# A change to a kernel

A Trainium2 kernel in raw Bass. Each change is traced through the code before it is run; then its result is given, and at the end why.

## The inputs

From the reference program:

~~~python
D_MODEL = 2048
BATCH = 1
SEQ = 256
DEPTH = 1
N_Q_HEADS = 16
N_KV_HEADS = 4
Q_GROUP = N_Q_HEADS // N_KV_HEADS
HEAD_DIM = 128
WINDOW = 128
BLOCK = 128
ATTN_WIDTH = N_Q_HEADS * HEAD_DIM
KV_WIDTH = N_KV_HEADS * HEAD_DIM
SSM_WIDTH = D_MODEL // 2
SSM_GROUP = 16
SSM_GROUPS = SSM_WIDTH // SSM_GROUP
SSM_STATE = 64
DT_MIN = 1e-3
DT_MAX = 1e-1
PEER_HEADS = 8
N_KEYS = 128
N_EXPERTS = N_KEYS * N_KEYS
PEER_QDIM = 256
PEER_HALF = PEER_QDIM // 2
PEER_TOPK = 16
PEER_TOKEN_BLOCK = 128
RMS_EPS = 1e-6
IN_WIDTH = ATTN_WIDTH + 2 * KV_WIDTH + SSM_WIDTH + 2 * D_MODEL
IN_SPLITS = (ATTN_WIDTH, ATTN_WIDTH + KV_WIDTH, ATTN_WIDTH + 2 * KV_WIDTH,
             ATTN_WIDTH + 2 * KV_WIDTH + SSM_WIDTH,
             ATTN_WIDTH + 2 * KV_WIDTH + SSM_WIDTH + D_MODEL)
DEPTH_2 = 2
GRID_W = 64
CTX_LEN = 256
Q_BLOCK = 128
ROPE_THETA = 10000.0
EPS = 1e-6
ALPHA = (2 * DEPTH_2) ** 0.25
BETA = (8 * DEPTH_2) ** -0.25
N_EVEN = (DEPTH_2 + 1) // 2
N_ODD = DEPTH_2 // 2
def setup_inputs(seed=0):
    out = dict(first_inputs(seed))
    for name, value in second_inputs(seed + 1).items():
        if name != "x":
            out[name + "_2"] = value
    return out
def setup_inputs(seed=0):
    import zlib
    import numpy as np
    out = dict(_drawn_inputs(seed))
    spreads = {}
    factors = {'mix_norm_g': 4.524,
     'q_norm_g': 8.0,
     'k_norm_g': 8.0,
     'attn_sink': 5.251,
     'ssm_a_re': 8.0,
     'ssm_b_re': 3.213,
     'ssm_b_im': 3.174,
     'ssm_c_re': 3.206,
     'ssm_c_im': 3.2,
     'ffn_norm_g': 3.051,
     'ctx_2': 8.0,
     'c_ctx_2': 4.546,
     'b_mod_2': 8.0,
     'a_q_norm_2': 8.0,
     'a_w_qb_2': 8.0,
     'a_kv_norm_2': 8.0,
     'a_w_kvb_2': 4.862,
     'c_w_in_2': 3.08,
     'c_q_norm_2': 8.0,
     'c_k_norm_2': 8.0,
     'c_w_out_2': 2.977}
    for name, (base, spread) in spreads.items():
        noise = np.random.default_rng([zlib.crc32(name.encode()), seed]).standard_normal(out[name].shape)
        drawn = base * np.exp(spread * noise) if base else spread * noise
        out[name] = __import__('jax').numpy.asarray(drawn.astype(out[name].dtype))
    for name, factor in factors.items():
        out[name] = (out[name] * factor).astype(out[name].dtype)
    return out
~~~

## The kernel

This version passes the check below. Parts that the changes do not touch are left out, as marked.

~~~python
from contextlib import ExitStack
import concourse.bass as bass
from concourse import mybir
import numpy as np
F32 = mybir.dt.float32
F32R = mybir.dt.float32r
U32 = mybir.dt.uint32
ALU = mybir.AluOpType
ACT = mybir.ActivationFunctionType
AX = mybir.AxisListType.X
P = 128
T = 256
D = 2048
KC = D // P
RING = 4
BLK = 16
HEADS, KVH, GROUP = 16, 4, 4
EPS = 1e-6
# ... lines 19 to 24 stand in the diff
MAGIC = 12582912.0
NEG = -1e30
LOWEST = -3.4e38
PHASES = [("u", 8), ("v", 4), ("mix", 136), ("gate", 12), ("glu", 16), ("attno", 16),
          ("wout", 16), ("wq", 16),
          ("down0", 64), ("up0", 64), ("down1", 64), ("up1", 64),
# ... lines 31 to 37 left out
G0, N0, A0 = {}, {}, {}
_g = _n = _a = 0
DENSE_AT = []
for _name, _c in PHASES:
    G0[_name], N0[_name], A0[_name] = _g, _n, _a
# ... lines 43 to 52 left out
for _name, _c in [("mix_g", 16), ("qg", 1), ("kg", 1), ("sink", 16), ("ffn_g", 16), ("ssm_re", 64),
                  ("ssm_im", 64), ("ssm_ls", 64), ("ssm_d", 8), ("cvec", 32), ("bmod", 96),
                  ("lng", 32), ("lnb", 32), ("convw", 24), ("aqn", 4), ("akvn", 4), ("cqn", 1),
                  ("ckn", 1), ("slope", 16), ("eps", 1), ("halfpi", 1), ("tab", 32)]:
    VEC[_name] = (_v, _c)
    _v += _c
NVEC = (_v + 7) // 8 * 8
CONST = {}
_v = 0
for _name, _c in [("ident", 128), ("ones", 128), ("pick", 8), ("iota", 128), ("perm_m", 128),
# ... lines 63 to 66 left out
UNROLLED = G0["down0"]
LAST = {4: G0["gate"], 5: G0["mix"] + MIX * 6 + 4, 6: G0["mix"] + MIX * 4 + 11}
SLOT, LOADS, BEFORE = [], [], []
_last, _uses = {r: -1 for r in range(7)}, {r: 0 for r in range(7)}
for _g in range(NTILES):
    _r = min((r for r in range(7) if _g < LAST.get(r, NTILES)), key=lambda r: (_last[r], r))
# ... lines 73 to 79 left out
class Tile:
    def __init__(self, phase, j, i=None, per=0, dper=None, acc=1, skip=0):
        self.i, self.gs = i, per
        self.ns = per if dper is None else dper
        g0 = G0[phase] + j + skip
# ... lines 85 to 117 left out
class Loop:
    def __init__(self, eng, times, sigs):
        self.eng, self.times, self.sigs = eng, times, sigs
    def __enter__(self):
        self.f = self.eng.Fori(0, self.times, 1)
# ... lines 123 to 132 left out
def build(nc, stream, vecs, consts, x_in, ctx_in, ssm_b, ssm_c, subkeys, out):
    es = ExitStack()
    with es:
# ... lines 136 to 159 left out
        TA = Dd + 112 * K
# ... lines 161 to 168 left out
        cs = small[:, 32:64].rearrange("p (k s) -> p k s", s=2)
# ... lines 170 to 183 left out
        _iota = CONST["iota"][0]
# ... lines 185 to 197 left out
        kt = place("kt", [P, 2, T], F32, TA)
        gp = place("gp", [P, T], F32, TA + 2 * K)
        ix = place("ix", [P, 2, 3, P], F32, TA + 3 * K)
        sv = place("sv", [P, 2, PH, TOPK], F32, TA + 6 * K)
# ... lines 202 to 210 left out
        idle = 1 - N0["up0"] % 2
        oh2 = place("oh2", [P, 2, 8, P], F32, 32 * K + idle * 8 * K)
        oh1 = place("oh1", [P, 2, 8, P], F32, 48 * K + idle * 8 * K)
        gw = place("gw", [P, 2, 8, P], F32, TA + 4 * K)
# ... lines 215 to 248 left out
        lnr = place("lnr", [P, 2, N2], F32, Dd + 114 * K)
# ... lines 250 to 253 left out
        csp = place("csp", [P, KC, 32], F32, Dd)
# ... lines 255 to 265 left out
        def md(layer, part, k, seq):
            return mods[:, layer, 16 * part + k, seq:seq + 1]
        def mdd(layer, part, k, seq):
            return mods[:, layer, bass.ds(k + 16 * part, 1), seq]
        def V(name, c=0, n=1):
            a = VEC[name][0] + c
            return vec[:, a:a + n]
        def Vd(name, c):
            return vec[:, bass.ds(c + VEC[name][0], 1)]
        def C(name, a=0, b=None):
            s, n = CONST[name]
            return cst[:, s + a:s + (n if b is None else b)]
# ... lines 278 to 281 left out
        def S(name):
            if name not in sems:
                sems[name] = es.enter_context(nc.semaphore(name))
            return sems[name]
        tile_loaded = [S(f"tile_loaded{r}") for r in range(7)]
        lo_done = [S("lo_done_pool"), S("lo_done_dve")]
        hi_done, mm_done = S("hi_done"), S("mm_done")
# ... lines 289 to 339 left out
        def of_group(n, i, s):
            return lambda c: at(n + c, i, s)
        def tokens(n, i, s, a=0, m=8):
            return slice(8 * n + a, 8 * n + a + m) if i is None else bass.ds(i * 8 * s + 8 * n + a, m)
# ... lines 344 to 346 left out
        def _(sp):
# ... lines 348 to 355 left out
            with sp.Fori(0, (NTILES - UNROLLED) // RING, 1) as i:
# ... lines 357 to 368 left out
        def _(act):
# ... lines 370 to 374 left out
            def norm_root(r, n):
                act.wait_ge(S("sum_done"), n + 4 * r)
                act.activation(rs[:, 0], bank(6, T), ACT.Sqrt, bias=V("eps"), scale=1.0 / D)\
                    .then_inc(S("root"), 1)
            def sqrt_table():
                act.activation(small[:, 8:9], V("eps"), ACT.Sqrt)
# ... lines 381 to 390 left out
            def split_hi(src, dst, ready, done, n=4, w=4, b0=0):
                for q in range(n):
                    if ready is not None:
                        act.wait_ge(ready, q + 1 + b0)
# ... lines 395 to 402 left out
            for j in range(8):
                hi_split(act, Tile("u", j).next())
                if j == 0:
                    act.activation(cs[:], V("cvec", 0, 32).rearrange("p (k s) -> p k s", s=2), ACT.Silu)\
                        .then_inc(S("cs_ready"), 1)
                    act.activation(s5w[:, 0], V("ssm_ls", 0, 64), ACT.Exp).then_inc(S("s5_act"), 1)
                if j == 2:
                    act.wait_ge(S("s5_dve"), 1)
                    act.activation(s5_r, s5w[:, 1], ACT.Exp).then_inc(S("s5_act"), 1)
# ... lines 412 to 468 left out
            def roots(g):
# ... lines 470 to 472 left out
                act.activation(rq5[:, 1:5], banks[:, 4:6, :].rearrange("p a (b t) -> p (a b) t", t=T),
                               ACT.Sqrt, bias=V("eps"), scale=1.0 / P)
                act.activation(rq5[:, 0], bank(6, T), ACT.Sqrt, bias=V("eps"), scale=1.0 / P)\
# ... lines 476 to 497 left out
            for h in range(HEADS):
                t = Tile("glu", h)
                act.wait_ge(S("negmax_ready"), h + 1)
                for b in range(2):
                    act.activation(sco[:, b], sco[:, b], ACT.Exp, bias=st[:, 2 + b:3 + b],
                                   accum_out=st[:, 4 + b:5 + b])
                act.activation(st[:, 6:8], st[:, 2:4], ACT.Exp, bias=V("sink", h)).then_inc(S("exp_done"), 1)
# ... lines 505 to 517 left out
            act.wait_ge(mm_done, G0["attno"])
# ... lines 519 to 537 left out
            act.wait_ge(mm_done, G0["wq"])
# ... lines 539 to 550 left out
            def up_act(half, a=0, b=16):
                with act.Fori(0, b - a, 1) as i:
                    for j in range(4):
                        hi_split(act, Tile(f"up{half}", j, i, 4, skip=4 * a).next())
            with act.Fori(0, SELECT, 1) as i:
                for j in range(4):
                    t = Tile("down0", j, i, 4)
# ... lines 558 to 575 stand in the diff
                return stage_end[:] if n == 31 else stage[:, n % 2]
            def gates_stage(n, i=None, s=0):
                g = of_group(n, i, s)
                act.wait_ge(S("gates_in"), g(1))
                if 2 <= n < 31 or i is not None:
                    act.wait_ge(S(f"g_stored{n % 2}"), at(16 * (n // 2), i, 8 * s))
                act.activation(staged(n).rearrange("p c t r -> p t c r"),
                               gate_banks(n)[:, :, HE:P].rearrange("p t (c r) -> p t c r", c=8), ACT.Copy)\
                    .then_inc(S("g_staged"), 1)
            def gates_store(n, i=None, s=0):
                act.wait_ge(S("g_staged"), of_group(n, i, s)(1))
                d = slice(n, n + 1) if i is None else bass.ds(i * s + n, 1)
# ... lines 588 to 594 stand in the diff
            gates_stage(1)
            gates_store(0)
            with act.Fori(0, 7, 1) as i:
                for n in range(4, 8):
                    gates_weigh(n, i, 4)
# ... lines 600 to 605 left out
            act.dma_start(C("rm"), consts[:, CONST["rm"][0]:CONST["rm"][0] + 1024]).then_inc(S("back"), 16)
            act.dma_start(C("rg"), consts[:, CONST["rg"][0]:CONST["rg"][0] + 512]).then_inc(S("back"), 16)
            up_act(0)
            act.wait_ge(mm_done, G0["down1"])
# ... lines 610 to 623 left out
            act.wait_ge(mm_done, G0["up1"])
# ... lines 625 to 628 left out
            act.wait_ge(mm_done, G0["up1"] + 16)
            for p in range(8):
                for k in (2 * p, 2 * p + 1):
                    m = act.activation(xc[:, k], xc[:, k], ACT.Identity, bias=md(0, 0, k, 1), scale=md(0, 1, k, 1))
# ... lines 633 to 636 left out
            def lat_in(b):
                act.wait_ge(S("spilled"), 8 + b + 1)
                for k in (2 * b, 2 * b + 1):
                    m = act.activation(hm[:, k], X[:, k], ACT.Identity, bias=md(0, 0, k, 0), scale=md(0, 1, k, 0))
# ... lines 641 to 658 left out
            def lat_root(f):
                act.wait_ge(S("lsum_done"), 4 * f + 4)
                act.activation(lrt[:, f], bank(6 + f), ACT.Sqrt, bias=V("eps"), scale=1.0 / 512)\
# ... lines 662 to 669 left out
            with act.Fori(0, 8, 1) as i:
# ... lines 671 to 680 left out
            with act.Fori(0, 2, 1) as i:
# ... lines 682 to 688 left out
            def m_exp(n):
                if n:
                    act.wait_ge(S("mtr_done"), n)
                for b in range(2):
                    act.wait_ge(S("mmax_ready"), 3 * n + b + 1)
                    act.activation(msc[:, b], bank(4 + b), ACT.Exp, bias=mst[:, n % 2, b:b + 1],
                                   accum_out=mst[:, n % 2, 4 + b:5 + b]).then_inc(S("mexp_done"), 1)
                act.wait_ge(S("mmax_ready"), 3 * n + 3)
                for b in range(2):
                    m_ = act.activation(msc[:, 2, b * T:(b + 1) * T], bank(6, T, b * T), ACT.Exp,
                                        bias=mst[:, n % 2, 2 + b:3 + b], accum_out=mst[:, n % 2, 6 + b:7 + b])
# ... lines 700 to 727 left out
            def act_out(name, layer, n):
                act.wait_ge(S("mixed"), 1 + layer)
                if layer:
# ... lines 731 to 733 left out
                if layer == 0:
# ... lines 735 to 737 left out
                def scaled(q):
                    if layer == 0:
                        x = XX[:, 4 * q:4 * q + 4, 0:n]
                        m = act.activation(x, x, ACT.Copy, scale=ALPHA)
                    else:
                        for k in range(4 * q, 4 * q + 4):
                            x = XX[:, k, 0:n]
                            m = act.activation(x, x, ACT.Identity, bias=V("lnb", k), scale=V("lng", k))
                    m.then_inc(S("xx_scaled"), 1)
                def square(i):
                    act.wait_ge(S("ln_cent"), 16 * layer + i + 1)
                    if i >= 4:
                        act.wait_ge(S("ln_sqadd"), 15 * layer + max(1, i - 4))
                    act.activation(lns[:, i % 4, 0:n], XX[:, i, 0:n], ACT.Square).then_inc(S("ln_sq"), 1)
                def mean(r, count):
                    act.wait_ge(S("ln_sum"), 3 * layer + r + 1)
                    act.activation(lnm[:, 0:n], bank(6, n), ACT.Copy, scale=1.0 / count).then_inc(S("ln_mean"), 1)
                for k in range(16):
                    hi_split(act, Tile(name, k).next())
                    if k < 2:
                        if layer == 0:
# ... lines 759 to 762 left out
                        mean(0, 4 * P)
                    for i in CENTER.get(k - 1, ()):
                        square(i)
                    if k == 14:
                        sqrt_table()
# ... lines 768 to 774 stand in the diff
                if k >= 4:
                    act.wait_ge(S("h2_pool") if k % 2 == 0 else S("h2_ready"), (k - 4) // 2 + 9)
                for s_ in range(2):
                    m = act.activation(hmr[:, k % 4, s_ * T:(s_ + 1) * T], XX[:, k, s_ * T:(s_ + 1) * T], ACT.Identity,
                                       bias=md(1, 0, k, s_), scale=md(1, 1, k, s_))
# ... lines 780 to 788 left out
            def k_head_act(j):
# ... lines 790 to 794 left out
                act.activation(xt(2, 2), bank(4).rearrange("p (a t) -> p a t", a=2), ACT.Sqrt, bias=V("eps"),
# ... lines 796 to 807 left out
            def q_root(h):
                act.wait_ge(S("qsum_done"), h + 1)
                act.activation(head_slot(h, ROOT), bank(4 + 2 * (h % 2), T), ACT.Sqrt, bias=V("eps"), scale=1.0 / P)\
# ... lines 811 to 827 left out
            for h in range(HEADS):
                for b in range(2):
                    act.wait_ge(S("h1max_ready"), 2 * h + b + 1)
                    act.activation(xt(2 * b, 2), bank(4 + b).rearrange("p (a t) -> p a t", a=2), ACT.Exp,
                                   bias=st[:, b:b + 1], accum_out=st[:, 4 + b:5 + b]).then_inc(S("h1exp_done"), 1)
# ... lines 833 to 841 left out
            for k in range(16):
                act.wait_ge(S("ln_done"), 16 + k + 1)
                x = XX[:, k, 0:T]
                act.activation(x, x, ACT.Identity, bias=V("lnb", 16 + k), scale=V("lng", 16 + k)).then_inc(S("out_ready"), 1)
        @block.gpsimd
        def _(pool):
# ... lines 848 to 851 left out
            def rotation(u):
# ... lines 853 to 856 left out
                A_ = lambda a: a.unsqueeze(2).to_broadcast([P, 16, 16])
                B_ = lambda a: a.unsqueeze(1).to_broadcast([P, 16, 16])
# ... lines 859 to 881 left out
            for j in range(16):
                lo_split(pool, Tile("attno", j).next(), 0)
            with pool.Fori(0, 4, 1) as i:
                for j in range(4):
                    lo_split(pool, Tile("wout", j, i, 4).next(), 0)
# ... lines 887 to 892 stand in the diff
                pool.wait_ge(mm_done, G0["up1"] + 20 + 4 * p)
                pool.tensor_tensor(h2_lo[:, c, T:], xc[:, c], h2_hi[:, c, T:].bitcast(F32), ALU.subtract)\
                    .then_inc(S("h2_pool"), 1)
            pool.wait_ge(lo_done[0], N0["mla0"] + 1)
            for hh in range(2):
                for j in range(4 - hh):
                    lo_split(pool, Tile(f"mla{hh}", j).next(), 0)
            with pool.Fori(0, 4, 1) as i:
# ... lines 901 to 908 left out
            for ph_, cnt in (("q1", 4), ("attn1", 4), ("cout", 3)):
                with pool.Fori(0, cnt, 1) as i:
# ... lines 911 to 915 left out
        def _(dve):
            chain = Sig(dve, S("dve_chain"))
            for b in range(4):
                dve.sem_inc(acc_free[b], 1)
            dve.wait_ge(S("in_ready"), 32)
            chain.link(dve.tensor_scalar(small[:, 0:1], V("qg"), float(P) ** -0.5, None, ALU.mult))
            chain.link(dve.tensor_scalar(small[:, 9:10], V("cqn"), float(P) ** -0.5, None, ALU.mult))
            lo_split(dve, Tile("u", 0), 1)
            W = lambda n: s5w[:, n]
            are, aim = V("ssm_re", 0, 64), V("ssm_im", 0, 64)
# ... lines 926 to 955 left out
            def norm(r, gain):
                dve.wait_ge(S("root"), r + 1)
# ... lines 958 to 963 left out
                for q in range(4):
                    for k in range(4 * q, 4 * q + 4):
                        m = dve.scalar_tensor_tensor(ht[:, k], X[:, k], V(gain, k), rs[:, 1], ALU.mult, ALU.mult)
# ... lines 967 to 973 left out
            TABV = V("tab", 0, 32)
            def cols(a, c0):
                return a[:, 8 * c0:8 * c0 + 8].unsqueeze(2).to_broadcast([P, 8, 32])
            def phases_dve(c0):
                if c0:
                    dve.wait_ge(S("tab_ready"), c0)
                tb = TABV.unsqueeze(1).to_broadcast([P, 8, 32])
# ... lines 981 to 1009 left out
            for j in range(8):
# ... lines 1011 to 1014 left out
                    .then_inc(acc_free[t.bank()], 1)
                if j == 0:
                    decay()
                if j == 1:
# ... lines 1019 to 1025 stand in the diff
                    dve.wait_ge(S("h_dve"), 4)
# ... lines 1027 to 1033 stand in the diff
                    coeffs_dve(0)
            dve.wait_ge(mm_done, Tile("v", 3).done())
            for tt in range(2):
                t = Tile("v", tt)
                dve.tensor_copy(v_tok[:, tt], bank(t.bank())).then_inc(acc_free[t.bank()], 1)
                dve.sem_inc(acc_free[Tile("v", 2 + tt).bank()], 1)
# ... lines 1040 to 1043 left out
            def demod(u):
# ... lines 1045 to 1048 left out
                dve.tensor_tensor(td[:], src, r[:, 0:1].to_broadcast([P, 2, T]), ALU.mult)
                if u:
                    dve.wait_ge(S("scanned"), u)
                dve.tensor_tensor(crossed, src, r[:, 1:2].to_broadcast([P, 2, T]), ALU.mult).then_inc(S("bu_free"), 1)
# ... lines 1053 to 1056 left out
            def scan(u):
                dve.wait_ge(S("td_ready"), u + 1)
                dec = s5_r[:, u:u + 1].to_broadcast([P, T])
# ... lines 1060 to 1062 left out
            def remod(u):
# ... lines 1064 to 1067 left out
                for f in range(2):
                    m = dve.tensor_tensor(turned(u, pq[u % 3][:, f]), scanned, r[:, f:f + 1].to_broadcast([P, 2, T]),
                                          ALU.mult)
                m.then_inc(S("pq_ready"), 1)
            def y_sum(c0):
# ... lines 1073 to 1075 left out
                dve.scalar_tensor_tensor(us2[:], qku[:, 20 + c0], V("ssm_d", c0), bank(6, T), ALU.mult, ALU.add)\
# ... lines 1077 to 1097 left out
            def heads_scaled(g):
                dve.wait_ge(S("root5"), g + 1)
                L(dve.reciprocal(rq5[:], rq5[:]))
                dve.scalar_tensor_tensor(qku[:, 16 + g], qku[:, 16 + g], V("kg"), rq5[:, 0], ALU.mult, ALU.mult)
# ... lines 1102 to 1104 left out
            for j in range(12):
# ... lines 1106 to 1116 left out
                if j == 10:
                    dve.wait_ge(S("mod_read"), 1)
                    for layer in range(2):
                        L(dve.tensor_tensor(mods[:, layer], mods[:, layer],
                                            V("bmod", 48 * layer, 48).unsqueeze(2).to_broadcast([P, 48, 2]), ALU.add))
# ... lines 1122 to 1130 left out
            for h in range(HEADS):
                t = Tile("glu", h)
                dve.wait_ge(S("scores_done"), h + 1)
                L(dve.scalar_tensor_tensor(sco[:].rearrange("p a t -> p (a t)"), C("nd"), V("slope", h),
                                           bank(4 + h % 2), ALU.mult, ALU.add))
                L(dve.tensor_reduce(st[:, 0:2], sco[:], AX, ALU.max))
                dve.tensor_scalar(st[:, 2:4], st[:, 0:2], V("sink", h), -1.0, ALU.max, ALU.mult)\
# ... lines 1138 to 1147 left out
                if h % 2:
# ... lines 1149 to 1152 left out
                    dve.sem_inc(acc_free[ta.bank()], 1)
                    dve.sem_inc(acc_free[t.bank()], 1)
# ... lines 1155 to 1194 left out
            def sub_top(j, tt):
# ... lines 1196 to 1198 left out
                if tt:
                    dve.sem_inc(S("sub_free"), 1)
# ... lines 1201 to 1209 left out
            io16 = C("iota", 0, TOPK).unsqueeze(1).to_broadcast([P, TOPK, TOPK])
            vals, idx = vv[:, 0, 0], ii[:, 0, 0]
            rows = lambda a: a.unsqueeze(2).to_broadcast([P, TOPK, TOPK])
            cols = lambda a: a.unsqueeze(1).to_broadcast([P, TOPK, TOPK])
# ... lines 1214 to 1220 left out
            def key_match(h, tt, f):
                L(dve.tensor_tensor(eq[:, f], rows(ii[:, 1 + f, 0]), io16, ALU.is_equal))
                L(dve.tensor_tensor(eq[:, f], eq[:, f], cols(ti[:, tt, 2 * h + f, :]), ALU.mult))
                L(dve.tensor_reduce(vv[:, 1 + f, 0], eq[:, f], AX, ALU.add))
            def second_half(h, tt):
                L(dve.max(vals[:, 8:16], flat(cand2)))
                L(dve.max_index(idx[:, 8:16], vals[:, 8:16], flat(cand2)))
                L(dve.tensor_scalar(ii[:, 1, 0], idx, 4, None, ALU.logical_shift_right))
                L(dve.tensor_scalar(ii[:, 2, 0], idx, 15, None, ALU.bitwise_and))
                L(dve.tensor_scalar(sv[:, tt, h], vals, vals[:, 0:1], None, ALU.subtract))
            def keys_found(h, tt):
                for f in range(2):
# ... lines 1233 to 1246 stand in the diff
                    sub_top(14 + n // 2, n % 2)
                elif n < 52:
                    (pair_sums, second_half, keys_found)[(n - 4) % 3]((n - 4) // 6, (n - 4) // 3 % 2)
                elif n == 53:
                    weights_found()
                if n == 51:
                    dve.sem_inc(S("sel_shifted"), 1)
                for h in (1, 0):
                    lo_split(dve, Tile("down0", n).next(), h)
            for n in range(2):
                dve.wait_ge(S("ix_turned"), n + 1)
# ... lines 1258 to 1275 stand in the diff
                dve.tensor_tensor(a, a, gate_banks(n)[:, :, 0:HE].rearrange("p t r -> p r t"), ALU.mult)\
                    .then_inc(S("gates_in"), 1)
# ... lines 1278 to 1284 stand in the diff
            scale(1)
            with dve.Fori(0, 7, 1) as i:
                for n in range(4, 8):
                    onehots(n, i, 4)
                    scale(n - 2, i, 4)
# ... lines 1290 to 1292 left out
            def up_dve(half):
                def rounded(j, i=None, skip=0):
                    e = lambda n: at(64 * half + skip + j + n, i, 4)
                    row = skip + j if i is None else i * 4 + (skip + j)
                    dve.wait_ge(mm_done, at(G0[f"up{half}"] + skip + j - 1, i, 4))
# ... lines 1298 to 1312 left out
            def spill(half, b):
                if b < 7:
                    dve.wait_ge(S("up_summed"), 7 * half + b + 1)
                else:
                    dve.wait_ge(mm_done, G0[f"up{half}"] + 64)
# ... lines 1318 to 1321 left out
            for layer in range(2):
                L(dve.tensor_scalar(mods[:, layer, 16:32], mods[:, layer, 16:32], 1.0, None, ALU.add))
# ... lines 1324 to 1349 left out
            def lat_norm(f):
                dve.wait_ge(S("lroot"), f + 1)
                L(dve.reciprocal(lrt[:, f], lrt[:, f]))
                for k in range(4):
                    L(dve.scalar_tensor_tensor(lat[:, 4 * f + k], lat[:, 4 * f + k], V("akvn" if f else "aqn", k),
                                               lrt[:, f], ALU.mult, ALU.mult))
            for j in range(9):
# ... lines 1357 to 1368 left out
                dve.sem_inc(S("lat_read"), 1)
                if j == 5:
                    lat_norm(0)
            def rotate(x, swapped, tabs, a, n, scratch):
                L(dve.tensor_tensor(scratch, swapped, C(tabs, a, a + n), ALU.mult))
                L(dve.tensor_tensor(x, x, C(tabs, 0, n), ALU.mult))
# ... lines 1375 to 1378 left out
            dve.sem_inc(S("lat_normed"), 1)
            dve.sem_inc(S("cv_done"), 1)
            with Loop(dve, 8, {chain: 6}) as i:
# ... lines 1382 to 1392 left out
                dve.sem_inc(acc_free[tc.bank()], 1)
                dve.sem_inc(acc_free[tu.bank()], 1)
# ... lines 1395 to 1402 left out
                dve.sem_inc(acc_free[tb.bank()], 1)
                dve.wait_ge(S("cvg_ready"), at(1, i, 1))
                dve.sem_inc(acc_free[tg.bank()], 1)
                L(dve.tensor_tensor(mx[:, i], cva[:], cvg[:], ALU.mult))
                dve.sem_inc(S("cv_done"), 1)
            with dve.Fori(0, 2, 1) as i:
# ... lines 1409 to 1438 left out
            for hh in range(2):
# ... lines 1440 to 1447 left out
                if hh == 0:
                    for m in range(4):
                        dve.wait_ge(S("swap_done"), m + 2)
                        rotate(qr[:, m], bank(4 + m % 2), "rm", N2, N2, mrt[:, 0])
                        dve.sem_inc(S("qr_ready"), 1)
# ... lines 1453 to 1463 left out
            dve.sem_inc(S("mixed"), 1)
# ... lines 1465 to 1469 left out
            def dve_out(name, layer, n):
                for q in range(3 * layer, 4):
                    if layer:
# ... lines 1473 to 1481 left out
                def add_centred(i):
                    dve.wait_ge(S("ln_cent"), 16 * layer + i + 1)
# ... lines 1484 to 1486 left out
                def add_square(i):
                    dve.wait_ge(S("ln_sq"), 16 * layer + i + 1)
# ... lines 1489 to 1493 left out
                    dve.wait_ge(S("ln_sqadd"), 15 * layer + i)
                for k in range(16):
                    t = Tile(name, k)
                    lo_split(dve, t.next(), 1)
                    dve.wait_ge(S("xx_scaled"), 4 * layer + k // 4 + 1)
                    dve.wait_ge(mm_done, t.done())
                    for s_ in range(n // T):
                        x = XX[:, k, s_ * T:(s_ + 1) * T]
                        m = dve.scalar_tensor_tensor(x, bank(t.bank(), T, s_ * T), md(layer, 2, k, s_), x, ALU.mult, ALU.add)
# ... lines 1503 to 1507 left out
                    if k == 3:
                        dve.sem_inc(S("ln_acc"), 1)
                    if k == 5:
                        dve.wait_ge(S("ln_mean"), 2 * layer + 1)
# ... lines 1512 to 1517 left out
                dve.sem_inc(S("ln_acc"), 1)
                add_square(15)
                dve.sem_inc(S("ln_acc"), 1)
                dve.wait_ge(S("ln_mean"), 2 * layer + 2)
                L(dve.tensor_tensor(lnr[:, 0, 0:n], lnm[:, 0:n], lnm[:, 0:n], ALU.mult))
# ... lines 1523 to 1529 stand in the diff
                    chain.inc(dve.tensor_tensor(x, x, lnm[:, 0:n], ALU.subtract))
                    return chain.now()
                def lo_odd(k):
                    dve.wait_ge(S("hm_hi"), 16 + k + 1)
                    dve.tensor_tensor(h2_lo[:, k], hmr[:, k % 4], h2_hi[:, k].bitcast(F32), ALU.subtract)\
                        .then_inc(S("h2_ready"), 1)
                ahead = shift(0)
                for k in range(16):
# ... lines 1538 to 1542 left out
                    dve.tensor_tensor(x, x, lnr[:, 1, 0:n], ALU.mult).then_inc(S("ln_done"), 1)
                    if layer == 0 and k >= 4 and k % 2 == 0:
                        lo_odd(k - 3)
                if layer == 0:
# ... lines 1547 to 1549 left out
            both = lambda name: V(name, 0, 16).unsqueeze(2).to_broadcast([P, 16, 2])
            L(dve.tensor_tensor(cs, sc, both("lnb"), ALU.mult))
            L(dve.tensor_tensor(sh, sh, cs, ALU.add))
            L(dve.tensor_tensor(sc, sc, both("lng"), ALU.mult))
            for name in ("lng", "lnb"):
                L(dve.tensor_scalar(V(name, 0, 16), V(name, 0, 16), ALPHA, None, ALU.mult))
# ... lines 1556 to 1562 left out
            def k_norm_dve(j):
                dve.wait_ge(S("kroot"), j + 1)
                L(dve.reciprocal(xt(4, 2), xt(2, 2)))
                dve.scalar_tensor_tensor(xt(6), k1[:, j, 0:T], V("ckn"), xt(4), ALU.mult, ALU.mult)\
                    .then_inc(S("kn_ready"), 1)
                L(dve.scalar_tensor_tensor(k1[:, j, T:N2], k1[:, j, T:N2], V("ckn"), xt(5), ALU.mult, ALU.mult))
                dve.wait_ge(S("kn_ready"), j + 1)
            def rope_dve(nrm, swapped, a, b, final):
                L(dve.tensor_tensor(a, swapped, C("rg", T, 2 * T), ALU.mult))
                L(dve.tensor_tensor(b, nrm, C("rg", 0, T), ALU.mult))
# ... lines 1573 to 1610 left out
            dve.sem_inc(S("h1_ready"), 1)
# ... lines 1612 to 1636 left out
            dve.sem_inc(S("mixed"), 1)
            dve_out("cout", 1, T)
        @block.tensor
        def _(pe):
            pe.wait_ge(S("in_ready"), 32)
            for q in range(4):
                pe.wait_ge(S("sq_ready"), q + 1)
                for k in range(4):
                    m = pe.matmul(bank(6, T), C("ones"), sq[:, q % 2, k], start=(q + k == 0), stop=(q + k == 6))
# ... lines 1646 to 1662 left out
            for j in range(4):
                t = Tile("v", j)
                wait_weights(pe, t)
                for tt in range(2):
                    o = Tile("v", tt)
                    if j == 0:
                        pe.wait_ge(acc_free[o.bank()], o.bank_free())
                    for c in range(4):
                        for n, (x, w) in enumerate(((h_hi, w_hi), (h_hi, w_lo), (h_lo, w_hi))):
                            m = pe.matmul(bank(o.bank()), x_tok(x, 4 * j + c, tt), w[:, t.par, 4 * c:4 * c + 4],
# ... lines 1673 to 1679 stand in the diff
                    pe.wait_ge(S("mod_out"), q // 4)
                pe.wait_ge(tile_loaded[t.slot], t.loaded())
                for j in range(4):
                    m = pe.matmul(banks[32 * j:32 * j + 32, 7, :], csp[:, 4 * (q % 4) + j], weights(t.slot)[:, 4 * j:4 * j + 4],
                                  start=(q % 4 == 0), stop=(q % 4 == 3))
                m.then_inc(mm_done, 1)
            def mod_turn(b):
                pe.wait_ge(S("mod_out"), b + 1)
                for n in range(4):
                    m = pe.matmul(bank(b // 3 % 2, 2, T + 8 * b + 2 * n), mtmp[:, n * P:(n + 1) * P], C("pick", 0, 2), start=True, stop=True)
                m.then_inc(S("mod_turned"), 1)
            def ssm_out(u):
# ... lines 1692 to 1694 left out
                    pe.wait_ge(S("y_ready"), c0)
                for n, (sel, f, z) in enumerate(((0, 0, 0), (2, 0, 1), (2, 1, 0), (1, 1, 1))):
                    for w in range(2):
                        j = (v + w) % 4
                        m = pe.matmul(banks[32 * j:32 * j + 32, 6, 0:T], c_out[:, c0 % 2, v + w, sel], pq[(u + w) % 3][:, f, z],
# ... lines 1700 to 1706 stand in the diff
                c0, v = u // 8, u % 8
                tiles = [Tile("mix", MIX * c0 + mix_at(v, n)) for n in range(len(SLOTS[v]))]
                if SLOTS[v][0]:
                    t = tiles.pop(0)
                    d = t.n0 - N0["mix"]
# ... lines 1712 to 1729 left out
            for j in range(12):
# ... lines 1731 to 1733 left out
                if j % 2 == 1 and j < 8:
# ... lines 1735 to 1737 left out
                    for a in range(2):
                        pe.matmul(bank(4 + a), C("ones"), sq5[:, 1 + 2 * a:3 + 2 * a], start=True, stop=True)
                    pe.matmul(bank(6, T), C("ones"), sq5[:, 0], start=True, stop=True).then_inc(S("norm5_done"), 1)
# ... lines 1741 to 1747 left out
            def probs_turn(h):
                pe.wait_ge(S("prb_ready"), h + 1)
                for kc in range(2):
                    for b in range(2):
                        m = pe.transpose(bank(6, P, kc * T + b * P), sco[:, b, kc * P:(kc + 1) * P], C("ident"))
# ... lines 1753 to 1785 left out
            def wout_sum(j):
                pe.wait_ge(S("sq_ready"), 4 + j + 1)
                pe.matmul(bank(6, T), C("ones"), sq[:, j // 4 % 2, j % 4], start=(j == 0), stop=(j == KC - 1))\
# ... lines 1789 to 1809 left out
                else:
                    sub_scores(j - 1)
            sub_scores(15)
            with pe.Fori(0, 15, 1) as i:
                for j in range(4):
# ... lines 1815 to 1834 stand in the diff
                m.then_inc(S("gate_mm"), 1)
            def up_pe(half):
                pe.wait_ge(S("gates_in"), (32, 48)[half])
                pe.wait_ge(S("g_staged"), 32)
                for b in range(4):
# ... lines 1840 to 1856 left out
                with pe.Fori(0, 14, 1) as i:
# ... lines 1858 to 1863 left out
            with pe.Fori(0, 7, 1) as i:
# ... lines 1865 to 1868 left out
            with pe.Fori(0, 16, 1) as i:
# ... lines 1870 to 1876 left out
            def lat_sum(k):
                pe.wait_ge(S("lsq_ready"), k + 1)
                pe.matmul(bank(6 + k // 4), C("ones"), lsq[:, k % 2], start=(k % 4 == 0), stop=(k % 4 == 3))\
                    .then_inc(S("lsum_done"), 1)
            def rope_swap():
                pe.wait_ge(S("lat_read"), 9)
                pe.matmul(bank(5), C("perm_m"), rk[:], start=True, stop=True).then_inc(S("swap_done"), 1)
# ... lines 1884 to 1894 left out
            with pe.Fori(0, 7, 1) as i:
                for j in range(4):
                    dense(pe, Tile("conv", j, i, 4, skip=4), xh2, xl2, N2, width=T)
            with pe.Fori(0, 2, 1) as i:
# ... lines 1899 to 1911 left out
            def m_turn(n):
                pe.wait_ge(S("mprob_ready"), n + 1)
                for kc in range(4):
                    for b in range(2):
                        pe.transpose(bank(kc // 2, P, kc % 2 * T + b * P), msc[:, b, kc * P:(kc + 1) * P], C("ident"))
                for kc in range(2):
                    for b in range(2):
                        mm = pe.transpose(bank(2, P, kc * T + b * P),
                                          msc[:, 2, b * T + kc * P:b * T + (kc + 1) * P], C("ident"))
# ... lines 1921 to 1937 left out
            for hh in range(2):
# ... lines 1939 to 1960 left out
                if hh == 0:
                    for m in range(4):
                        if m >= 2:
                            pe.wait_ge(S("qr_ready"), m - 1)
                        pe.matmul(bank(4 + m % 2), C("perm_m"), qr[:, m], start=True, stop=True)\
# ... lines 1966 to 1973 left out
            def pe_out(name, layer, n):
                first = T * layer
                xh, xl = (lambda k: h2_hi[:, k, first:first + n]), (lambda k: h2_lo[:, k, first:first + n])
                def x_wait(q):
                    return lambda: pe.wait_ge(S("mx_ready"), 4 * layer + q + 1)
                def acc_sum(r, b, a):
                    pe.wait_ge(S("ln_acc"), 4 * layer + r + 1)
                    pe.matmul(bank(b, n), C("ones"), acc[:, a, 0:n], start=True, stop=True).then_inc(S("ln_sum"), 1)
# ... lines 1982 to 1986 left out
                pe.wait_ge(S("ln_mean"), 2 * layer + 1)
# ... lines 1988 to 2007 left out
            def k_sum(j):
                pe.wait_ge(S("ksq_ready"), j + 1)
                pe.matmul(bank(4), C("ones"), xt(0, 2), start=True, stop=True).then_inc(S("ksum_done"), 1)
            def k_swap(j):
                pe.wait_ge(S("kn_ready"), j + 1)
                pe.matmul(bank(5, T), C("perm_g"), xt(6), start=True, stop=True).then_inc(S("kswap_done"), 1)
# ... lines 2014 to 2018 left out
            def q_sum(h):
                pe.wait_ge(S("qsq_ready"), h + 1)
                pe.matmul(bank(4 + 2 * (h % 2), T), C("ones"), head_slot(h, SQ), start=True, stop=True)\
                    .then_inc(S("qsum_done"), 1)
            def q_swap(h):
                t = Tile("q1", h)
                pe.wait_ge(acc_free[t.bank()], t.a0 // 4 + 2)
                pe.matmul(bank(5 + 2 * (h % 2), T), C("perm_g"), head_slot(h, NRM), start=True, stop=True)\
# ... lines 2027 to 2046 left out
            for h in range(HEADS):
# ... lines 2048 to 2052 left out
                for kc in range(4):
                    for b in range(2):
                        m = pe.transpose(bank(6 + kc // 2, P, kc % 2 * T + b * P),
                                         XX[:, 2 * b + kc // 2, T + kc % 2 * P:T + (kc % 2 + 1) * P], C("ident"))
# ... lines 2057 to 2066 left out
def lay_out(inp):
# ... lines 2068 to 2094 left out
    cb, cc, cu, cg = (tiles(a[:, s:s + 1024]) for s in (0, 1024, 2048, 4160))
# ... lines 2096 to 2111 left out
    V = np.zeros((P, NVEC), f)
    def put(name, a):
        s, n = VEC[name]
        V[:, s:s + n] = a
    put("mix_g", feat(A["mix_norm_g"][0])); put("qg", feat(A["q_norm_g"][0])); put("kg", feat(A["k_norm_g"][0]))
    put("sink", np.broadcast_to(A["attn_sink"][0], (P, 16))); put("ffn_g", feat(A["ffn_norm_g"][0]))
    for nm, key in (("ssm_re", "ssm_a_re"), ("ssm_im", "ssm_a_im")):
        put(nm, A[key][0].reshape(2, 8, 4, 2, 64).transpose(3, 4, 1, 0, 2).reshape(P, 64))
# ... lines 2120 to 2130 left out
    put("eps", f(EPS)); put("halfpi", f(np.pi / 2))
# ... lines 2132 to 2137 left out
    putc("ident", np.eye(P, dtype=f)); putc("ones", 1.0); putc("iota", r[None].astype(f))
# ... lines 2139 to 2181 left out
    return {"stream": c_(stream.reshape(NTILES, P, BLK, P)), "vecs": V, "consts": Cc, "x_in": c_(x),
# ... lines 2183 to 2195 left out
~~~

## The check

Each version is built for the chip and then run in the instruction-level simulator with its race detector on. The run must end, and the outputs must be finite and agree with the reference within bounds. A version can fail by a data race, a semaphore race, a deadlock, NaN or inf, wrong values, a read of memory that it has not written, or a refusal by the build. The simulator fills memory that was never written with NaN and refuses most reads of bytes that still belong to an earlier tile.

## Change 1, to the kernel above

~~~diff
--- before.py
+++ after.py
@@ -19,6 +19,7 @@
 TOPK = 16
 PH = 8
 SELECT = 13
+FUSED, POOLED = 3, 6
 MLAH = 8
 ALPHA = float(4 ** 0.25)
 TURN = 6.283185
@@ -558,18 +559,18 @@
                     hi_split(act, t.next())
                     down_act(t, i * 4 + j)
             act.wait_ge(S("sel_shifted"), 1)
-            act.activation(sv[:], sv[:], ACT.Exp).then_inc(S("sel_exp"), 1)
+            act.activation(sv[:], sv[:], ACT.Exp).then_inc(S("sel_acts"), 1)
             with act.Fori(0, 16 - SELECT, 1) as i:
                 for j in range(4):
                     t = Tile("down0", j, i, 4, skip=4 * SELECT)
                     hi_split(act, t.next())
                     down_act(t, i * 4 + (j + 4 * SELECT))
-            act.sem_inc(S("acts_done"), 1)
+            act.sem_inc(S("sel_acts"), 1)
             def gates_weigh(n, i=None, s=0):
                 g = of_group(n, i, s)
                 act.wait_ge(S("oh1_ready"), g(1))
                 act.wait_ge(S("gate_mm"), g(1))
-                for t in range(8):
+                for t in range(FUSED, 8):
                     m = act.activation(gw[:, n % 2, t], oh1[:, n % 2, t], ACT.Copy, scale=gp[:, tokens(n, i, s, t, 1)])
                 m.then_inc(S("gw_ready"), 1)
             def staged(n):
@@ -588,7 +589,7 @@
                 act.dma_start(g_out.rearrange("c r n q -> r c n q")[:, :, d],
                               staged(n).rearrange("p c t r -> p c (t r)").unsqueeze(2))\
                     .then_inc(S(f"g_stored{n % 2}"), 16)
-            act.wait_ge(S("kt_ready"), 1)
+            act.wait_ge(S("keys_ready"), 2)
             for n in range(4):
                 gates_weigh(n)
             gates_stage(0)
@@ -768,7 +769,7 @@
                 square(15)
                 mean(1, D)
                 act.wait_ge(S("ln_acc"), 4 + 4 * layer)
-                act.activation(lnr[:, 0, 0:n], lnr[:, 0, 0:n], ACT.Sqrt, bias=V("eps")).then_inc(S("ln_root"), 1)
+                act.activation(lnr[:, 0, 0:n], lnr[:, 0, 0:n], ACT.Sqrt, bias=V("eps")).then_inc(S("root"), 1)
             act_out("aout", 0, N2)
             def next_in(k):
                 act.wait_ge(S("ln_done"), k + 1)
@@ -887,6 +888,16 @@
             with pool.Fori(0, 4, 1) as i:
                 for j in range(4):
                     lo_split(pool, Tile("wq", j, i, 4).next(), 0)
+            def onehots_pool(n, i=None, s=0):
+                pool.wait_ge(S("gate_mm"), of_group(n, i, s)(1))
+                key = kt[:, 1, tokens(n, i, s, 0, POOLED)].unsqueeze(2).to_broadcast([P, POOLED, P])
+                io = C("iota").unsqueeze(1).to_broadcast([P, POOLED, P])
+                pool.tensor_tensor(oh2[:, n % 2, 0:POOLED], key, io, ALU.is_equal).then_inc(S("oh2_pool"), 1)
+            pool.wait_ge(S("keys_ready"), 2)
+            pool.wait_ge(mm_done, G0["up0"])
+            with pool.Fori(0, 8, 1) as i:
+                for n in range(4):
+                    onehots_pool(n, i, 4)
             for p in range(8):
                 c = slice(2 * p, 2 * p + 2)
                 pool.wait_ge(S("hm_hi"), p + 1)
@@ -1019,7 +1030,7 @@
                     dve.wait_ge(S("ht_ready"), 4)
                     L(dve.memset(csp[:], 0.0))
                     dve.wait_ge(S("cs_ready"), 1)
-                    dve.tensor_copy(csp[:, :, 0:2], cs[:]).then_inc(S("csp_ready"), 1)
+                    dve.tensor_copy(csp[:, :, 0:2], cs[:]).then_inc(S("mix_in"), 1)
                 if j == 3:
                     gains()
                 if j == 4:
@@ -1027,7 +1038,7 @@
                     phases_dve(0)
             for b in range(4):
                 dve.wait_ge(acc_free[b], 2)
-            dve.sem_inc(S("u_ready"), 1)
+            dve.sem_inc(S("mix_in"), 1)
             for j in range(4):
                 lo_split(dve, Tile("v", j).next(), 1)
                 if j == 2:
@@ -1233,14 +1244,14 @@
                     key_match(h, tt, f)
                 L(dve.tensor_scalar(ix[:, tt, 0:2, h * TOPK:(h + 1) * TOPK], vv[:, 1:3, 0], 1.0, None, ALU.mult))
             def weights_found():
-                dve.wait_ge(S("sel_exp"), 1)
+                dve.wait_ge(S("sel_acts"), 1)
                 L(dve.tensor_reduce(mt[:, 0:16], sv[:].rearrange("p a h k -> p (a h) k"), AX, ALU.add))
                 L(dve.reciprocal(mt[:, 16:32], mt[:, 0:16]))
                 for tt in range(2):
                     L(dve.tensor_tensor(ix[:, tt, 2].rearrange("p (h k) -> p h k", k=TOPK), sv[:, tt],
                                         mt[:, 16 + 8 * tt:24 + 8 * tt].unsqueeze(2).to_broadcast([P, PH, TOPK]),
                                         ALU.mult))
-                dve.sem_inc(S("ix_ready"), 1)
+                dve.sem_inc(S("keys_ready"), 1)
             dve.wait_ge(lo_done[0], N0["down0"] + 1)
             for n in range(64):
                 if n < 4:
@@ -1258,18 +1269,24 @@
                 dve.tensor_copy(kt[:, n], bank(4 + n, T))
             dve.wait_ge(S("ix_turned"), 3)
             L(dve.tensor_copy(gp[:], bank(6, T)))
-            dve.sem_inc(S("kt_ready"), 1)
+            dve.sem_inc(S("keys_ready"), 1)
             dve.wait_ge(mm_done, G0["up0"])
             def onehots(n, i=None, s=0):
                 g = of_group(n, i, s)
                 if i is not None or n >= 2:
                     dve.wait_ge(S("gw_ready"), g(-1))
-                for o, f, ready in ((oh1, 0, S("oh1_ready")), (oh2, 1, S("oh2_ready"))):
-                    if f:
-                        dve.wait_ge(S("gate_mm"), g(1))
-                    key = kt[:, f, tokens(n, i, s)].unsqueeze(2).to_broadcast([P, 8, P])
-                    io = C("iota").unsqueeze(1).to_broadcast([P, 8, P])
-                    dve.tensor_tensor(o[:, n % 2], key, io, ALU.is_equal).then_inc(ready, 1)
+                m = 8 - FUSED
+                key = kt[:, 0, tokens(n, i, s, FUSED, m)].unsqueeze(2).to_broadcast([P, m, P])
+                io = C("iota").unsqueeze(1).to_broadcast([P, m, P])
+                dve.tensor_tensor(oh1[:, n % 2, FUSED:], key, io, ALU.is_equal).then_inc(S("oh1_ready"), 1)
+                dve.wait_ge(S("gate_mm"), g(1))
+                for t in range(FUSED):
+                    dve.tensor_scalar(gw[:, n % 2, t], C("iota"), kt[:, 0, tokens(n, i, s, t, 1)],
+                                      gp[:, tokens(n, i, s, t, 1)], ALU.is_equal, ALU.mult)
+                m = 8 - POOLED
+                key = kt[:, 1, tokens(n, i, s, POOLED, m)].unsqueeze(2).to_broadcast([P, m, P])
+                io = C("iota").unsqueeze(1).to_broadcast([P, m, P])
+                dve.tensor_tensor(oh2[:, n % 2, POOLED:], key, io, ALU.is_equal).then_inc(S("oh2_ready"), 1)
             def scale(n, i=None, s=0):
                 dve.wait_ge(S("gate_mm"), of_group(n, i, s)(3))
                 a = ab[:, :, tokens(n, i, s)]
@@ -1278,7 +1295,7 @@
             onehots(0)
             onehots(1)
             onehots(2)
-            dve.wait_ge(S("acts_done"), 1)
+            dve.wait_ge(S("sel_acts"), 2)
             dve.wait_ge(acc_free[(A0["up0"] - 1) % 4], (A0["up0"] - 1) // 4 + 2)
             scale(0)
             onehots(3)
@@ -1523,7 +1540,7 @@
                 dve.wait_ge(S("ln_sum"), 3 * layer + 3)
                 dve.scalar_tensor_tensor(lnr[:, 0, 0:n], bank(7, n), 1.0 / D, lnr[:, 0, 0:n], ALU.mult, ALU.subtract)\
                     .then_inc(S("ln_acc"), 1)
-                dve.wait_ge(S("ln_root"), 1 + layer)
+                dve.wait_ge(S("root"), 3 + layer)
                 L(dve.reciprocal(lnr[:, 1, 0:n], lnr[:, 0, 0:n]))
                 def shift(k):
                     x = XX[:, k, 0:n]
@@ -1673,7 +1690,7 @@
                                           start=(j + c + n == 0), stop=(j == 3 and c == 3 and n == 2))
                 m.then_inc(mm_done, 1)
                 if j == 1:
-                    pe.wait_ge(S("u_ready"), 1)
+                    pe.wait_ge(S("mix_in"), 2)
                     bu(0)
             def mod_tile(t, q):
                 if q % 4 == 0 and q:
@@ -1700,7 +1717,7 @@
                                       start=(v < 4 and n == 0), stop=(v >= 4 and n == 3))
                         if n == 3:
                             m.then_inc(S("out_done"), 1)
-            pe.wait_ge(S("csp_ready"), 1)
+            pe.wait_ge(S("mix_in"), 2)
             q = 0
             bu(1)
             for u in range(UNITS):
@@ -1815,20 +1832,20 @@
                     dense(pe, Tile("down0", j, i, 4), xh1, xl1)
             for j in range(60, 64):
                 if j == 63:
-                    pe.wait_ge(S("ix_ready"), 1)
+                    pe.wait_ge(S("keys_ready"), 1)
                     for n in range(3):
                         for tt in range(2):
                             m = pe.transpose(bank(4 + n, P, tt * P), ix[:, tt, n], C("ident"))
                         m.then_inc(S("ix_turned"), 1)
                 dense(pe, Tile("down0", j), xh1, xl1)
-            pe.wait_ge(S("kt_ready"), 1)
+            pe.wait_ge(S("keys_ready"), 2)
             pe.sem_inc(S("gate_mm"), 2)
             def gates_pe(n, i=None, s=0):
                 g = of_group(n, i, s)
                 if i is not None or n >= 4:
                     pe.wait_ge(S("gates_in"), g(-3))
                     pe.wait_ge(S("g_staged"), g(-3))
-                for ready in ("oh2_ready", "gw_ready"):
+                for ready in ("oh2_ready", "oh2_pool", "gw_ready"):
                     pe.wait_ge(S(ready), g(1))
                 for t in range(8):
                     m = pe.matmul(gate_banks(n)[:, t], oh2[:, n % 2, t], gw[:, n % 2, t], start=True, stop=True)
~~~

### Trace

1. The hunks in order:
- `FUSED, POOLED = 3, 6` are new.
- ACT: `sel_exp` and `acts_done` merge into `sel_acts`, and `gates_weigh` writes only gw rows 3..7.
- ACT: `kt_ready` becomes `keys_ready` at 2.
- ACT: `ln_root` becomes `root`.
- Pool: a new `onehots_pool` writes oh2 rows 0..5 and increments `oh2_pool`.
- DVE: `csp_ready` and `u_ready` merge into `mix_in`.
- DVE: `ix_ready` and `kt_ready` merge into `keys_ready`.
- DVE: `onehots` writes oh1 rows 3..7, gw rows 0..2 and oh2 rows 6..7.
- DVE: the waits on `sel_acts` (2) and `root` (3+layer) replace the old ones.
- PE: waits on `mix_in` 2 (twice), on `keys_ready` 1 then 2, and on `oh2_pool` in `gates_pe`.

2. `mix_in`. DVE increments it at the csp copy in the u loop, and again by `sem_inc` after that loop. Both PE waits ask for 2, so neither can pass on one increment alone. Could PE now be held too long at `bu(0)`? The csp copy needs `cs_ready`, which ACT raises at j == 0 of its u loop, and it stands before the old `u_ready` in DVE's program. PE's v tiles are not needed for it, so no cycle appears.

3. `sel_acts`. The Exp over `sv` gives 1 and the `sem_inc` after the last down0 tiles gives 2. Could the `sem_inc` satisfy `weights_found`'s wait for 1? DVE runs `weights_found` at n == 53, before `lo_split(dve, Tile("down0", n).next(), h)` for n = 53 and later. PE's later tiles need those low halves. ACT's `down_act` for tile 63 consumes tile 63's product (its body is left out), so the `sem_inc` lies behind DVE's passing of the first wait. The first wait is therefore met only by the Exp. The wait for 2 before `scale(0)` needs both.

4. `keys_ready`. `weights_found` gives 1, and PE waits 1 at j == 63. The second increment follows `dve.wait_ge(S("ix_turned"), 3)`, which those PE transposes raise, so the two are ordered around PE's first wait. ACT, Pool and PE then wait 2. Pool newly reads kt across engines. The kt copies stand before `L(dve.tensor_copy(gp[:], bank(6, T)))` on DVE, which the Trainium skill's PSUM page calls a strict FIFO queue. The gp copy is linked by L before the `sem_inc`, so kt is in place when Pool sees 2.

5. `root`. `norm_root(r, n)` leaves it at r+1 and `norm` waits r+1; with r = 0 and 1 it ends at 2. The layer norms then make 3 and 4, and DVE waits `3 + layer`. All these increments come from ACT. Each layer's Sqrt waits for DVE's `ln_acc`, far after `norm(1)` has passed. Printed neighbours use `root5`, `lroot` and `kroot`; the semaphore of `q_root` is on a left-out line.

6. `gate_mm` counting. PE adds 2, then one per group, so a wait for n+1 means groups 0..n-2 are finished.
- Group 0 needs 1 and group 1 needs 2, both met by the initial 2.
- Group 2 needs 3, that is group 0's matmuls done, and it reuses slot 0.
- Group 31 needs 32, that is groups 0..29 done, and it uses slot 1 after group 29.

Thus Pool's oh2 rows and DVE's fused gw rows do not overwrite a slot that PE still reads.

7. Who tells PE that gw rows 0..2 are ready? `gw_ready` is raised by ACT alone, for rows 3..7. On DVE the three `tensor_scalar` writes come before the oh2 `tensor_tensor` that raises `oh2_ready`, in the same FIFO. PE waits `oh2_ready`, `oh2_pool` and `gw_ready`, each at n+1, so all eight rows of both operands are covered: gw 0..2 by DVE and 3..7 by ACT, oh2 0..5 by Pool and 6..7 by DVE. ACT reads oh1 rows 3..7, exactly those DVE writes, and rows 0..2 have no reader left.

8. Values and shapes. The fused form gives (iota == kt key) * gp. `kt[:, 0, tokens(n, i, s, t, 1)]` is [P, 1], as is gp, both F32; the Vector page asks that two pointer scalars share a dtype. The output is [P, 128], matching iota. Pool's key is [P, 6, 128] from tokens 8g..8g+5 and DVE's is tokens 8g+6 and 8g+7. Pool's 8 trips of 4 make 32 groups; at i = 7, n = 3 the start is 224+24 = 248, which ends inside 256. Pool touches SBUF only.

9. oh2's bytes. They lie at 32K + idle*8K, with idle the parity opposite `N0["up0"]`, so apparently the weight buffer last used by down0. Pool waits `pool.wait_ge(mm_done, G0["up0"])`, as DVE does, so its last matmul is over. Could ACT's later splits overwrite oh2 before Pool and PE are done? `scale(31)` waits gate_mm 34, all 32 groups, before the last `gates_in`. `gates_stage` for that group waits on it, and `up_act(0)` and the rm/rg loads come later in ACT's program. The iota reads by Pool end before `oh2_pool`, inside the same chain.

10. gw's bytes are written by DVE earlier than ACT's first gw write. gw starts at TA+4K and takes 8K, over ix (TA+3K..6K) and sv (TA+6K..7K). Is ix still being read? DVE has passed `ix_turned` 3, so PE's transposes are done. ACT's Exp of sv ended before `weights_found`. What lies from TA+7K to TA+12K is on left-out lines. An ACT scratch there would matter, because DVE writes slot 1 before its `sel_acts` 2 wait; no printed line shows one.

11. Deadlock. `onehots(2)` needs gw_ready 1 and gate_mm 3. Those need group 0 from ACT (after keys_ready 2), from Pool (idle after wq, with waits already met) and from DVE's own `onehots(0)`, which needs only `gate_mm` 1. In the loop, `onehots(4)` needs gate_mm 5, i.e. groups up to 2. Group 2 in PE asks for no `gates_in`, since that wait begins at n = 4. Group 4 in PE needs `gates_in` 1, which `scale(0)` gives before. Pool only follows gate_mm and waits for nothing behind itself. No cycle closes.

12. Forecast: the semaphore merges keep their order, and the split rows are complete. The riskiest new access is DVE's write of gw rows 0..2 beside ACT's rows; `oh2_ready` publishes it and `dve.wait_ge(S("gate_mm"), g(1))` guards its reuse. The remaining doubt is the unseen overlay under gw. The version is expected to pass.

Verdict before the run: it passes the check (chance of passing: 84 in 100).

### Result

The version was refused by the build.

~~~text
AssertionError: tensor_tensor on nc.gpsimd: is_equal with in0 dt.float32, in1 dt.float32 and out dt.float32 has no Pool-engine datapath: with a floating-point out the Pool engine runs only pow, or add, subtract and mult on floating-point inputs (neuron-cc: NCC_IBIR766 "the Pool engine only supports pow/add/subtract/mult for float TensorTensor", or NCC_IXCG966 / NCC_IXCG083 when in0 is a 32- or 64-bit integer); use nc.vector.tensor_tensor
  line 2210, in kernel: build(nc, **args, out=out)
  line 847, in build: @block.gpsimd
  line 900, in _: onehots_pool(n, i, 4)
  line 895, in onehots_pool: pool.tensor_tensor(oh2[:, n % 2, 0:POOLED], key, io, ALU.is_equal).then_inc(S("oh2_pool"), 1)
~~~

## Trying a fix

The message refuses `pool.tensor_tensor(oh2[:, n % 2, 0:POOLED], key, io, ALU.is_equal)`, first reached from `onehots_pool(n, i, 4)`. Both inputs, `kt` and `iota`, and the output `oh2` are float32. For a floating-point output, a Pool `tensor_tensor` on floating-point inputs may only be pow, add, subtract or mult. The change moved a legal DVE comparison to Pool with its form unchanged. The other printed Pool `tensor_tensor`, into `h2_lo`, subtracts and is legal. To keep the change's split, the repair must still write rows 0 to 5 of `oh2` as 0.0 or 1.0 on Pool, with one `oh2_pool` increment per group. The refusal concerns the two-tensor form, so each row can compare `iota` with its token's `[P, 1]` key through `tensor_scalar`, the form the change already uses for DVE's rows of `gw`. That Pool accepts it is likely, not shown.

~~~diff
--- before.py
+++ after.py
@@ -891,7 +891,8 @@
             def onehots_pool(n, i=None, s=0):
                 pool.wait_ge(S("gate_mm"), of_group(n, i, s)(1))
-                key = kt[:, 1, tokens(n, i, s, 0, POOLED)].unsqueeze(2).to_broadcast([P, POOLED, P])
-                io = C("iota").unsqueeze(1).to_broadcast([P, POOLED, P])
-                pool.tensor_tensor(oh2[:, n % 2, 0:POOLED], key, io, ALU.is_equal).then_inc(S("oh2_pool"), 1)
+                for t in range(POOLED):
+                    m = pool.tensor_scalar(oh2[:, n % 2, t], C("iota"), kt[:, 1, tokens(n, i, s, t, 1)], None,
+                                           ALU.is_equal)
+                m.then_inc(S("oh2_pool"), 1)
             pool.wait_ge(S("keys_ready"), 2)
             pool.wait_ge(mm_done, G0["up0"])
~~~

The refused two-tensor comparison disappears, and six row comparisons write the same values. Every Q7 core works through them in order, so the increment on the last row covers all six; `oh2_pool` still counts 32 groups. The main risk is that the build also refuses `is_equal` in Pool's `tensor_scalar`. The bytes under `gw`, partly on left-out lines, could also hide a second fault. A pass is somewhat more likely than not. Chance of passing: 66 in 100.

The patched version passed the check.

The run confirms that this build accepts `ALU.is_equal` in Pool's `tensor_scalar`, and the whole check passes; the patched version was not run on a chip. The patch cures the fault for the check. It adds no wait and keeps Pool's six rows of `oh2`; it gives up only the single broadcast instruction per group, for six row instructions. The risk named for the bytes under `gw` partly rests on left-out lines; no fault showed there.

## Why change 1 failed

The rule belongs to an operation, an instruction form, an engine and the operands' dtypes together, and it comes from the build's message. Before the change, DVE made this comparison in `dve.tensor_tensor(o[:, n % 2], key, io, ALU.is_equal)`, so Pool's limit did not touch it.

On a chip. The build refuses this version, so no program exists and nothing reaches a chip.

The trace in hindsight. Step 8 left the gap. It checked shapes, token ranges and scalar dtypes, and for Pool's legality said only "Pool touches SBUF only." It did not test the operation against Pool's form of the instruction.

The diff shows what needed the check: a comparison between F32 operands, newly issued from `pool`, while the older printed Pool `tensor_tensor` uses `ALU.subtract`.

Step 12 named DVE's write of gw rows 0..2 as the riskiest new access, whereas the new pair of engine and operation stopped the build, so its forecast of a pass was false. The refused version could not test the semaphore order of steps 2 to 7 and 11. The patched version kept the merged semaphores and the waits, and it ran through the check without a race or a deadlock.

To carry over. When a change moves an elementwise instruction from DVE to Pool, check the operation together with its dtypes against what Pool's form of that instruction accepts: by this message a `tensor_tensor` there with floating-point inputs and output takes only pow, add, subtract and mult.
